# A change to a kernel

A Trainium2 kernel in Tile. Each change is traced through the code before it is run; then its result is given, and at the end why.

## The inputs

From the reference program:

~~~python
D_MODEL = 1024
BATCH = 1
SEQ = 512
DEPTH = 1
D_MIX = D_MODEL
D_CONV = 512
N_CONV_GROUPS = 8
CONV_WIDTH = 3
N_HEADS = 8
HEAD_DIM = 64
D_ATTN = N_HEADS * HEAD_DIM
D_IN = 3 * D_CONV + 3 * D_ATTN
MOBA_BLOCK = 256
MOBA_TOPK = 3
Q_CHUNK = 64
N_GROUPS = 4
EXPERTS_PER_GROUP = 8
N_EXPERTS = N_GROUPS * EXPERTS_PER_GROUP
TOP_K_INNER = 2
D_EXPERT = 512
DISPATCH_BLOCK = 256
PLE_DIM = 256
LN_EPS = 1e-5
DEEPNORM_ALPHA = (2 * DEPTH) ** 0.25
DEEPNORM_BETA = (8 * DEPTH) ** -0.25
kernel_name = "hymba_conv_moba_hmoe_deepnorm"
_drawn_inputs = setup_inputs
def setup_inputs(seed: int = 0) -> dict:
    key = jax.random.key(seed)
    ks = jax.random.split(key, 20)
    f32 = jnp.float32
    nrm = lambda k, shape, sc: jax.random.normal(k, shape, f32) * sc
    L = DEPTH
    return {
        "x": nrm(ks[0], (BATCH, SEQ, D_MODEL), 1.0),
        "p": nrm(ks[1], (DEPTH, BATCH, SEQ, PLE_DIM), 1.0),
        "w_in": nrm(ks[2], (L, D_MODEL, D_IN), D_MODEL ** -0.5),
        "w_conv": nrm(ks[3], (L, CONV_WIDTH, D_CONV), CONV_WIDTH ** -0.5),
        "w_out": nrm(ks[4], (L, D_MIX, D_MODEL), D_MIX ** -0.5 * DEEPNORM_BETA),
        "ln1_g": 1.0 + nrm(ks[5], (L, D_MODEL), 0.02),
        "ln1_b": nrm(ks[6], (L, D_MODEL), 0.02),
        "w_router_g": nrm(ks[7], (L, D_MODEL, N_GROUPS), D_MODEL ** -0.5),
        "b_router_g": nrm(ks[8], (L, N_GROUPS), 0.01),
        "w_router_e": nrm(ks[9], (L, D_MODEL, N_EXPERTS), D_MODEL ** -0.5),
        "b_router_e": nrm(ks[10], (L, N_EXPERTS), 0.01),
        "w_gate": nrm(ks[11], (L, N_EXPERTS, D_MODEL, D_EXPERT), D_MODEL ** -0.5),
        "w_up": nrm(ks[12], (L, N_EXPERTS, D_MODEL, D_EXPERT), D_MODEL ** -0.5),
        "w_down": nrm(ks[13], (L, N_EXPERTS, D_EXPERT, D_MODEL), D_EXPERT ** -0.5 * DEEPNORM_BETA),
        "w_ple_gate": nrm(ks[14], (L, D_MODEL, D_MODEL), D_MODEL ** -0.5),
        "w_ple_proj": nrm(ks[15], (L, PLE_DIM, D_MODEL), PLE_DIM ** -0.5 * DEEPNORM_BETA),
        "ln2_g": 1.0 + nrm(ks[16], (L, D_MODEL), 0.02),
        "ln2_b": nrm(ks[17], (L, D_MODEL), 0.02),
    }
def setup_inputs(seed=0):
    import zlib
    import numpy as np
    out = dict(_drawn_inputs(seed))
    spreads = {}
    factors = {'b_router_g': 21.743, 'b_router_e': 8.0, 'ln2_g': 8.181, 'ln2_b': 8.22}
    for name, (base, spread) in spreads.items():
        noise = np.random.default_rng([zlib.crc32(name.encode()), seed]).standard_normal(out[name].shape)
        drawn = base * np.exp(spread * noise) if base else spread * noise
        out[name] = __import__('jax').numpy.asarray(drawn.astype(out[name].dtype))
    for name, factor in factors.items():
        out[name] = (out[name] * factor).astype(out[name].dtype)
    return out
~~~

## The kernel

This version passes the check below. Parts that the changes do not touch are left out, as marked.

~~~python
from collections import deque
from contextlib import ExitStack
from functools import partial
import concourse.bass as bass
import concourse.tile as tile
from concourse import mybir
from concourse._compat import with_exitstack
F32 = mybir.dt.float32
F32R = mybir.dt.float32r
BF16 = mybir.dt.bfloat16
I32 = mybir.dt.int32
U32 = mybir.dt.uint32
AF = mybir.ActivationFunctionType
ALU = mybir.AluOpType
AX = mybir.AxisListType
P = 128
T = 512
NT = T // P
D = 1024
KD = D // P
NH = 8
HD = 64
NE = 32
EPG = 8
FE = 512
CAP = 64
NBLK = T // CAP
GE = 4
NG = NE // GE
NP = NE // 2
NR = 8 + NE
ALPHA = 2.0 ** 0.25
EPS = 1e-5
NEG = -1.0e30
SEL = 1024.0
N_SLOTS = 23
WARM = 9
AHEAD, AHEAD_R = {}, 1
PLE_EARLY, PLE = 1, {6: 3, 8: 3, 10: 3, 12: 3, 13: 1, 14: 2}
WEIGHTS = [1.5, 0, 1.5, 0] + [3, 1.5] + [0, 1.5, 0]
C_ID = 0
C_TRI = C_ID + P
C_MASK = C_TRI + P
C_IOTA = C_MASK + P
C_EIOTA = C_IOTA + CAP
C_GIOTA = C_EIOTA + NE
C_SMOD = C_GIOTA + NE
C_KEY = C_SMOD + 1
C_KE = C_KEY + (NBLK - 1) * NE
C_KO = C_KE + (NBLK - 1) * NE
C_END = C_KO + (NBLK - 1) * NE
class Big:
    def __init__(self, s, t):
        self.s, self.t = s, t
def quarter(t, i):
    return t[:, i * 512:(i + 1) * 512]
class Slots:
    def __init__(self, pool, n):
        self.pool, self.q, self.n = pool, deque(range(n)), 0
    def take(self, shape, dtype=F32):
        s = self.q.popleft()
        self.n += 1
        return Big(s, self.pool.tile(list(shape), dtype, tag=f"u{s}", name=f"big{self.n}"))
    def give(self, *bigs):
        for b in bigs:
            self.q.append(b.s)
    def left(self):
        return len(self.q)
@with_exitstack
def hybrid_moe_layer_kernel(ctx: ExitStack, tc: tile.TileContext, xT, xtok, pT, w_in, w_conv, w_out, ln1, w_r,
# ... lines 71 to 73 left out
    cpool = ctx.enter_context(tc.tile_pool(name="cpool", bufs=1))
    upool = ctx.enter_context(tc.tile_pool(name="upool", bufs=1))
    spool = ctx.enter_context(tc.tile_pool(name="spool", bufs=2))
    psum = ctx.enter_context(tc.tile_pool(name="psum", bufs=1, space=bass.MemoryType.PSUM))
    slots = Slots(upool, N_SLOTS)
    banks = {"mm": 2, "s": 3, "y": 2, "z": 1}
    def ps(tag):
        return psum.tile([P, 512], F32, tag=tag, name=f"ps_{tag}", bufs=banks[tag])
    def sm(name, shape, dtype=F32, bufs=2):
        return spool.tile(list(shape), dtype, tag=name, name=name, bufs=bufs)
    def split(hi, lo, raw):
        nc.scalar.copy(hi, raw)
        nc.vector.tensor_sub(lo, raw, hi.bitcast(F32))
    def split_parts(hi, lo, raw, n):
        a = hi.t.shape[1] // n
        for i in range(n):
            c = slice(i * a, (i + 1) * a)
            split(hi.t[:, c], lo.t[:, c], raw.t[:, c])
            if i == n - 1:
                slots.give(raw)
            yield
    def mm3(o, ah, al, bh, bl, first, last):
        nc.tensor.matmul(o, ah, bh, start=first, stop=False)
        nc.tensor.matmul(o, ah, bl, start=False, stop=False)
        nc.tensor.matmul(o, al, bh, start=False, stop=last)
# ... lines 99 to 101 left out
    def pump(reserve, ahead=99):
        while queue and slots.left() > reserve and len(loaded) < ahead and queue[0][0] not in closed:
            key, src, shape = queue.popleft()
            b = slots.take(shape)
            if callable(src):
                src(b.t)
            else:
                nc.sync.dma_start(b.t, src)
            loaded[key] = b
    wants, got = deque(), {}
    def claim(key, shape, dtype=F32, urgent=False):
        (wants.appendleft if urgent else wants.append)((key, shape, dtype))
    def serve(all_=True):
        while wants and slots.left():
            key, shape, dtype = wants.popleft()
            got[key] = slots.take(shape, dtype)
        if all_ and not wants:
            pump(0)
    def grab(key):
        if key not in got:
            serve(False)
        return got.pop(key)
    def need(key):
        while key not in loaded:
            pump(slots.left() - 1)
        return loaded.pop(key)
    cs = cpool.tile([P, C_END], F32, name="cs")
    wconv = cpool.tile([P, 4, 3], F32, name="wconv")
    wr = cpool.tile([P, KD, NR], F32, name="wr")
    br = cpool.tile([1, NR], F32, name="br")
    one1 = cpool.tile([1, P], F32, name="one1")
    ident = cs[:, C_ID:C_ID + P]
    iota = cs[:, C_IOTA:C_IOTA + CAP]
    eiota = cs[:, C_EIOTA:C_EIOTA + NE]
    giota = cs[:, C_GIOTA:C_GIOTA + NE]
    smod = cs[:, C_SMOD:C_SMOD + 1]
    identb = cpool.tile([P, P], BF16, name="identb")
    trib = cpool.tile([P, P], BF16, name="trib")
    maskb = cpool.tile([P, P], BF16, name="maskb")
    onesb = cpool.tile([P, P], BF16, name="onesb")
    lnc = cpool.tile([P, 4], F32, name="lnc")
    zerob = cpool.tile([P, P], BF16, name="zerob")
    nc.gpsimd.memset(onesb, 1.0)
    nc.gpsimd.memset(zerob, 0.0)
    nc.gpsimd.memset(one1, 1.0)
    nc.gpsimd.memset(lnc[:, 0:1], EPS)
    nc.gpsimd.memset(lnc[:, 3:4], EPS * D)
    nc.gpsimd.memset(lnc[:, 1:2], -0.5)
    nc.gpsimd.memset(lnc[:, 2:3], -1.0)
    warm = ps("z")
    for _ in range(WARM):
        nc.tensor.matmul(warm, zerob, onesb[:, 0:1].to_broadcast([P, 512]), start=True, stop=True)
# ... lines 154 to 157 left out
    for k, e in first:
        nc.sync.dma_start(xr[k // 4].t[:, k % 4:k % 4 + e - k], xT[:, k:e])
        nc.sync.dma_start(w0.t[:, k:e], w_in[order[0]][:, k:e])
    for c in order[1:]:
        queue.append((("w", c), w_in[c], [P, KD, 256]))
    pump(0, 2)
    nc.sync.dma_start(cs, cst)
    nc.sync.dma_start(wconv, w_conv)
    nc.sync.dma_start(wr, w_r)
    nc.sync.dma_start(br, b_r)
    for j in (2, 3):
        queue.append((("wo", j), w_out[j], [P, 2, D]))
    for j in range(2):
        queue.append((("x", j), xtok[j], [P, 2, D]))
    for j in (0, 1):
        queue.append((("wo", j), w_out[j], [P, 2, D]))
    queue.append((("ln1",), ln1.broadcast_to([P, 2 * D]), [P, 2 * D]))
    def load_half(n, h, q, t):
        for i in range(2):
            nc.sync.dma_start(t[:, i].rearrange("p (a n) -> p a n", a=2),
                              w_e[n, 8 + 2 * q + i][:, :, h * 512:(h + 1) * 512])
    def proj_part(t, c):
        return t[:, 1024 + (c % 2) * 512:1536 + (c % 2) * 512].rearrange("p (k n) -> p k n", k=2)
    def load_proj(t, c):
        nc.sync.dma_start(proj_part(t, c), w_pp[:, :, c * 256:(c + 1) * 256])
    def load_pq(t):
        nc.sync.dma_start(t[:, 0:2 * T].rearrange("p (k n) -> p k n", k=2), pT)
        load_proj(t, 0)
        load_proj(t, 1)
    tasks = {}
    for n in sorted(PLE):
        t = PLE_EARLY + sum(len(v) for v in tasks.values())
        tasks[n] = list(range(t, t + PLE[n]))
# ... lines 191 to 207 left out
    for k, e in first:
        a, b = k // 4, slice(k % 4, k % 4 + e - k)
        split(xh[a].t[:, b], xl[a].t[:, b], xr[a].t[:, b])
        split(wh.t[:, k:e], wl.t[:, k:e], w0.t[:, k:e])
    slots.give(*xr, w0)
    nc.gpsimd.tensor_copy(identb, ident)
    nc.gpsimd.tensor_copy(trib, cs[:, C_TRI:C_TRI + P])
    nc.gpsimd.tensor_copy(maskb, cs[:, C_MASK:C_MASK + P])
    heads = {}
    vt = slots.take([P, NT, FE])
    yah = slots.take([P, 4, T], F32R)
    yal = slots.take([P, 4, T], F32R)
    att = {}
    ybank = {}
    def head_tiles(half):
        u = [slots.take([P, 4 * T], F32R) for _ in range(3)]
        for h in range(4):
            heads[4 * half + h] = [quarter(u[i].t, h) for i in range(3)]
        heads[("u", half)] = u
    def put_q(hp, o):
        for h in range(2):
            r, z = slice(64 * h, 64 * h + 64), slice(64 - 64 * h, 128 - 64 * h)
            q = heads[2 * hp + h][0]
            nc.scalar.activation(q[r], o[r], AF.Copy, scale=HD ** -0.5)
            nc.vector.scalar_tensor_tensor(q[z], o[r], HD ** -0.5, q[r].bitcast(F32), op0=ALU.mult, op1=ALU.subtract)
    def put_k(hp, o):
        for h in range(2):
            r, z = slice(64 * h, 64 * h + 64), slice(64 - 64 * h, 128 - 64 * h)
            _, kh, kl = heads[2 * hp + h]
            nc.scalar.copy(kh[r], o[r])
            nc.scalar.copy(kh[z], o[r])
            nc.vector.tensor_sub(kl[r], o[r], kh[r].bitcast(F32))
            nc.vector.tensor_sub(kl[z], o[r], kh[r].bitcast(F32))
    def att_bufs(n):
        return [quarter(att[n].t, 2 * (n % 2) + h) for h in range(2)]
# ... lines 243 to 262 left out
    def att_turn(n):
        i = n % 4
        for h, p in enumerate(att_bufs(n)):
            t = ps("y")
            for j in range(i + 1):
                nc.tensor.transpose(t[:, j * P:(j + 1) * P], p[:, j * P:(j + 1) * P], ident)
            (nc.scalar.copy if h else nc.vector.tensor_copy)(p[:, 0:(i + 1) * P], t[:, 0:(i + 1) * P])
    def att_values(n):
        hp, i = divmod(n, 4)
        pts = att_bufs(n)
# ... lines 273 to 288 left out
    def att_step(limit):
        a, b, c = pos
        if a < limit:
            att_scores(a)
            pos[0] += 1
        if b < a - 1 or a == limit and b < a:
            att_turn(b)
            pos[1] += 1
        if c < b:
            att_values(c)
            pos[2] += 1
# ... lines 300 to 318 left out
    def load_wo(j):
        raw = need(("wo", j))
        woh[j], wol[j] = slots.take([P, 2, D], F32R), slots.take([P, 2, D], F32R)
        return split_parts(woh[j], wol[j], raw, 2)
    parts = deque()
    def step_pieces(i):
        for _ in range((2, 1, 1, 2)[i]):
            piece()
    def ready_chunk(ci):
        raw = need(("w", order[ci]))
        h, l = slots.take([P, KD, 256], F32R), slots.take([P, KD, 256], F32R)
        ready[ci] = (h, l)
        return split_parts(h, l, raw, 4)
    def piece():
        while parts:
            try:
                return next(parts[0])
            except StopIteration:
                parts.popleft()
# ... lines 338 to 402 left out
    def project(tt, half, yh, yl, js):
        o = ps("mm")
        ts, cs_ = slice(tt * P, (tt + 1) * P), slice(half * 512, (half + 1) * 512)
        for k in range(4):
            j, r = js[k // 2], k % 2
            mm3(o, yh.t[:, k, ts], yl.t[:, k, ts], woh[j].t[:, r, cs_], wol[j].t[:, r, cs_], k == 0, k == 3)
        return o
    xres = [need(("x", j)) for j in range(2)]
    def row(tt, half=None):
        t = xres[tt // 2].t[:, tt % 2]
        return t if half is None else t[:, half * 512:(half + 1) * 512]
    for tt in range(NT):
# ... lines 415 to 422 left out
    def norm(t, st, g, b):
        mv, rs = sm("mv", [P, 2]), sm("rs", [P, 1])
        nc.vector.bn_aggr(mv, st)
        nc.gpsimd.tensor_tensor(rs, mv[:, 1:2], lnc[:, 0:1], op=ALU.add)
        nc.gpsimd.tensor_tensor(rs, rs, lnc[:, 1:2], op=ALU.pow)
        nc.vector.scalar_tensor_tensor(t, t, mv[:, 0:1], g, op0=ALU.subtract, op1=ALU.mult)
        nc.vector.scalar_tensor_tensor(t, t, rs, b, op0=ALU.mult, op1=ALU.add)
# ... lines 430 to 433 left out
    rm = cpool.tile([P, NT, NE], F32, name="rm")
    rmb = cpool.tile([P, NT, NE], BF16, name="rmb")
    mb = cpool.tile([P, NT, NE], BF16, name="mb")
    wtok = cpool.tile([P, NT, NE], F32, name="wtok")
    def mix_row(tt):
        st = sm("st", [P, 2, 6])
        for half in range(2):
            o = project(tt, half, ych, ycl, (0, 1))
            r = row(tt, half)
            nc.vector.tensor_add(r, r, o)
            nc.vector.bn_stats(st[:, half], r)
        norm(row(tt), st, ln1t.t[:, 0:D], ln1t.t[:, D:2 * D])
    def turn_row(tt):
        t = row(tt)
        for q in range(2):
            o = ps("y")
            for k in range(4):
                c = 4 * q + k
                nc.tensor.transpose(o[:, k * P:(k + 1) * P], t[:, c * P:(c + 1) * P], ident)
            (nc.vector.tensor_copy if tt == NT - 1 and q else nc.scalar.copy)(
                x1T[tt // 2].t[:, 4 * q:4 * q + 4, (tt % 2) * P:(tt % 2 + 1) * P], o.rearrange("p (k n) -> p k n", k=4))
        h, l = x1h[tt // 2].t[:, tt % 2], x1l[tt // 2].t[:, tt % 2]
        nc.scalar.copy(h, t)
        nc.gpsimd.tensor_sub(l, t, h.bitcast(F32))
        if tt % 2:
            slots.give(xres[tt // 2])
    def logits(tt):
        o = ps("s")
        hs = [slice(i * CAP, (i + 1) * CAP) for i in range(2)]
        for h in hs:
            nc.tensor.matmul(o[h, 0:NR], one1[:, h], br, start=True, stop=False)
        for k in range(KD):
            for i, h in enumerate(hs):
                c = (tt % 2) * P + i * CAP
                nc.tensor.matmul(o[h, 0:NR], x1T[tt // 2].t[:, k, c:c + CAP], wr[:, k], start=False, stop=(k == KD - 1))
        return o
    wsp = cpool.tile([P, NT, NE, 2], F32R, name="wsp")
    lgs = cpool.tile([P, NT, 4], F32, name="lgs")
    gtop = cpool.tile([P, NT, 8], F32, name="gtop")
    etop = cpool.tile([P, NT, 8], F32, name="etop")
    jf = cpool.tile([P, NT, 2], F32, name="jf")
    m1 = cpool.tile([P, NT, NE], F32, name="m1")
    def route(tt, o):
        i8, gf, le, j8 = sm("i8", [P, 8], U32), sm("gf", [P, 1]), sm("le", [P, NE]), sm("j8", [P, 8], U32)
        nc.vector.max(gtop[:, tt], o[:, 0:8])
        nc.vector.max_index(i8, gtop[:, tt], o[:, 0:8])
        nc.vector.tensor_copy(gf, i8[:, 0:1])
        nc.vector.tensor_scalar(le, giota, gf, NEG, op0=ALU.not_equal, op1=ALU.mult)
        nc.vector.tensor_add(le, le, o[:, 8:NR])
        nc.vector.max(etop[:, tt], le)
        nc.vector.max_index(j8, etop[:, tt], le)
        nc.vector.tensor_copy(jf[:, tt], j8[:, 0:2])
        nc.vector.tensor_scalar(m1[:, tt], eiota, jf[:, tt, 0:1], None, op0=ALU.is_equal)
        nc.vector.scalar_tensor_tensor(mb[:, tt], eiota, jf[:, tt, 1:2], m1[:, tt], op0=ALU.is_equal, op1=ALU.add)
        nc.vector.tensor_copy(lgs[:, tt], o[:, 0:4])
    def token_weights():
# ... lines 490 to 494 left out
        yield
        w2 = sm("w2", [P, 2, NT], bufs=1)
        nc.vector.tensor_reduce(sg, eg, axis=AX.X, op=ALU.add)
        nc.vector.scalar_tensor_tensor(sg, dl, 1.0, sg, op0=ALU.add, op1=ALU.mult)
        nc.vector.reciprocal(w2[:, 0], sg)
        nc.vector.tensor_mul(w2[:, 1], w2[:, 0], dl)
        nc.vector.tensor_sub(wtok, mb, m1)
        nc.vector.tensor_mul(wtok, wtok, w2[:, 1, :, None].to_broadcast([P, NT, NE]))
        nc.vector.tensor_mul(m1, m1, w2[:, 0, :, None].to_broadcast([P, NT, NE]))
        nc.vector.tensor_add(wtok, wtok, m1)
        nc.vector.tensor_copy(wsp[:, :, :, 0], wtok)
        nc.vector.tensor_sub(wsp[:, :, :, 1], wtok, wsp[:, :, :, 0].bitcast(F32))
        yield
    def rank(tt):
        r = ps("s")
        nc.tensor.matmul(r[:, 0:NE], trib, mb[:, tt], start=True, stop=(tt == 0))
        for t2 in range(tt):
            nc.tensor.matmul(r[:, 0:NE], onesb, mb[:, t2], start=False, stop=(t2 == tt - 1))
        nc.vector.scalar_tensor_tensor(rm[:, tt], mb[:, tt], SEL, r[:, 0:NE], op0=ALU.mult, op1=ALU.add)
        nc.vector.tensor_scalar(rmb[:, tt], rm[:, tt], -SEL, None, op0=ALU.add)
    ple = {}
    def halve(key, raw):
        yield (key, 1)
        ple[key] = hi, lo = [grab((key, i)) for i in range(2)]
        yield from split_parts(hi, lo, raw, 2)
    def ple_start():
        for j in range(2):
            for i in range(2):
                claim((("x", j), i), [P, KD, 2 * P], F32R)
            yield from halve(("x", j), x1T[j])
    def ple_chunk(c):
        for i in range(2):
            claim((("pg", c), i), [P, KD, 256], F32R)
        yield (("pg", c), 1)
        yield from halve(("pg", c), ple["raw"] if c == 0 else need(("pg", c)))
    def ple_task(n):
        c, tt = divmod(n, NT)
        if n == 0:
            ple["pq"], ple["raw"] = need(("pq",)), need(("pg", 0))
        pq = ple["pq"].t
        cc, ts = slice(c * 256, (c + 1) * 256), slice((tt % 2) * P, (tt % 2 + 1) * P)
        o = ps("s")
        if n < PLE_EARLY:
            for k in range(KD):
                nc.tensor.matmul(o[:, 0:256], x1T[tt // 2].t[:, k, ts], ple["raw"].t[:, k], start=(k == 0), stop=(k == KD - 1))
                if k % 2:
                    yield 0.9
        else:
            (xh, xl), (gh, gl) = ([b.t for b in ple[key]] for key in (("x", tt // 2), ("pg", c)))
            for k in range(KD):
                mm3(o[:, 0:256], xh[:, k, ts], xl[:, k, ts], gh[:, k], gl[:, k], k == 0, k == KD - 1)
                if k % 2:
                    yield 0.65
        for k in range(2):
            nc.tensor.matmul(o[:, 256:512], pq[:, k * T + tt * P:k * T + (tt + 1) * P], proj_part(pq, c)[:, k],
                             start=(k == 0), stop=(k == 1))
        if tt == 3:
            slots.give(*ple["pg", c])
            if c < 2:
                load_proj(pq, c + 2)
            if c == 3:
                slots.give(ple["pq"], *(b for j in range(2) for b in ple["x", j]))
        yield 0.4
        s = sm("ps", [P, 256])
        nc.scalar.activation(s, o[:, 0:256], AF.Sigmoid)
        nc.vector.tensor_mul(s, s, o[:, 256:512])
        yield 0.01
        r = row(tt)[:, cc]
        nc.gpsimd.tensor_tensor(r, r, s, op=ALU.add)
        yield 0.01
    def gather_piece(xe, pt, k, n):
        o = ps("s")
        for i, (tt, src) in enumerate((tt, s) for tt in range(NT) for s in (x1h, x1l)):
            nc.tensor.matmul(o[:, 0:n], src[tt // 2].t[:, tt % 2, k * P:(k + 1) * P], pt[:, tt],
                             start=(i == 0), stop=(i == 2 * NT - 1))
        (nc.scalar.copy if k % 2 else nc.vector.tensor_copy)(xe[:, k], o[:, 0:n])
    def slot_weights(ws, sel, wcol, n):
        o = ps("z")
        for tt in range(NT):
            nc.tensor.matmul(o[0:n * CAP, 0:2 * n], sel(tt), wcol(tt), start=(tt == 0), stop=(tt == NT - 1))
        for i in range(n):
            r = slice(i * CAP, (i + 1) * CAP)
            nc.vector.tensor_reduce(ws[r, 0:1], o[r, 2 * i:2 * i + 2], axis=AX.X, op=ALU.add)
    pts, xe, wsl = {}, {}, {}
    def select(g, tts=range(NT)):
        if tts[0] == 0:
            xe[g] = grab(("xe", g)) if g else slots.take([P, KD, GE, CAP])
            wsl[g] = [sm("wsl", [P, 1], bufs=6) for _ in range(2)]
            if g % 2 == 0:
                pts[g // 2] = grab(("pts", g)) if g else slots.take([P, NT, 2 * GE, CAP], F32R)
        b = pts[g // 2]
        hs = slice((g % 2) * GE, (g % 2 + 1) * GE)
        for tt in tts:
            nc.vector.tensor_tensor(b.t[:, tt, hs], iota[:, None, :].to_broadcast([P, GE, CAP]),
                                    rm[:, tt, g * GE:(g + 1) * GE, None].to_broadcast([P, GE, CAP]), op=ALU.is_equal)
    def group_weights(g, q):
        b = pts[g // 2]
        r, c = (g % 2) * GE + 2 * q, g * GE + 2 * q
        slot_weights(wsl[g][q], lambda tt: b.t[:, tt, r:r + 2].rearrange("p e s -> p (e s)"),
                     lambda tt: wsp[:, tt, c:c + 2].rearrange("p e h -> p (e h)"), 2)
    def gather_first(tts, banks4=None):
        n = GE * CAP
        o = banks4
        if o is None:
            o = [ps("mm") for _ in range(2)] + [ps("y") for _ in range(2)]
            for b in o:
                nc.tensor.matmul(b, zerob, onesb[:, 0:1].to_broadcast([P, 512]), start=True, stop=False)
        for k in range(KD):
            d = o[k // 2][:, (k % 2) * n:(k % 2 + 1) * n]
            for tt in tts:
                pt = pts[0].t[:, tt, 0:GE].rearrange("p e s -> p (e s)")
                for s in (x1h, x1l):
                    nc.tensor.matmul(d, s[tt // 2].t[:, tt % 2, k * P:(k + 1) * P], pt,
                                     start=False, stop=(k % 2 == 1 and tt == NT - 1 and s is x1l))
            if k % 2 and tts[-1] == NT - 1:
                (nc.scalar.copy if k % 4 == 3 else nc.vector.tensor_copy)(
                    xe[0].t[:, k - 1:k + 1].rearrange("p k e s -> p (k e s)"), o[k // 2])
        return o
    def gather_group(g):
        b = pts[g // 2]
        hs = (g % 2) * GE
        for k in range(KD):
            gather_piece(xe[g].t.rearrange("p k e s -> p k (e s)"),
                         b.t[:, :, hs:hs + GE].rearrange("p t e s -> p t (e s)"), k, GE * CAP)
            if k % 4 == 3:
                group_weights(g, k // 4)
            if k == KD - 1 and g % 2:
                slots.give(pts.pop(g // 2))
            yield 0.9
    def step(gen, n):
        for _ in range(n):
            next(gen, None)
    def until(gen, n):
        for _ in range(n):
            yield next(gen)
    def first_weights():
        for q in range(2):
            group_weights(0, q)
            yield 0.9
    for tt in range(3):
        mix_row(tt)
    turn_row(0)
# ... lines 637 to 641 left out
    for tt in (1, 2):
# ... lines 643 to 650 left out
    for tt in range(3):
# ... lines 652 to 666 left out
    def place(t, cols, n):
        o = ps("s")
        m = n * CAP
        for tt in range(NT):
            for i in range(n):
                nc.tensor.matmul(o[i * CAP:(i + 1) * CAP, tt * P:(tt + 1) * P],
                                 cols(tt)[:, i:i + 1].to_broadcast([P, CAP]), identb, start=True, stop=True)
        nc.vector.tensor_scalar(t[0:m], o[0:m], smod[0:m], None, op0=ALU.is_equal)
    def gate_up(o, k, xs, ws):
        for a in range(2):
            for i, (x, w) in enumerate(zip(xs, ws)):
                nc.tensor.matmul(o[a][i * CAP:(i + 1) * CAP], x, w[:, a * FE:(a + 1) * FE],
                                 start=(k == 0), stop=(k == KD - 1))
    def swiglu(h, o, ws, n):
        m = n * CAP
        nc.scalar.activation(h[0:m], o[0][0:m], AF.Sigmoid)
        nc.vector.tensor_mul(h[0:m], h[0:m], o[0][0:m])
        nc.vector.scalar_tensor_tensor(h[0:m], h[0:m], ws[0:m, 0:1], o[1][0:m], op0=ALU.mult, op1=ALU.mult)
    def turn_hidden(h, n):
        m = n * CAP
        o = ps("z")
        for f in range(4):
            nc.tensor.transpose(o[:, f * m:(f + 1) * m], h[0:m, f * P:(f + 1) * P], ident[0:m, 0:m])
        ht = sm("ht", [P, 4, P], bufs=1)
        nc.scalar.copy(ht[:, :, 0:m], o[:, 0:4 * m].rearrange("p (f n) -> p f n", f=4))
        return ht
    def down(o, f, ht, ws):
        for h in range(2):
            for i, w in enumerate(ws):
                r = slice(i * CAP, (i + 1) * CAP)
                nc.tensor.matmul(o[h][r], ht[:, f, r], w[:, h * 512:(h + 1) * 512], start=(f == 0), stop=(f == 3))
    def halves(y, h):
        return [quarter(y, 2 * h + i) for i in range(2)]
    def split_out(y, o, n):
        m = n * CAP
        nc.scalar.copy(y[0][0:m], o[0:m])
        nc.vector.tensor_sub(y[1][0:m], o[0:m], y[0][0:m].bitcast(F32))
    def scatter(tt, h, pt, y, n, first=False, total=None):
        m = n * CAP
        o = ps("s")
        for i in range(2):
            nc.tensor.matmul(o, pt[0:m, tt * P:(tt + 1) * P], y[i][0:m], start=(i == 0), stop=(i == 1))
        r = row(tt, h)
        if first:
            hs = slice(h * 512, (h + 1) * 512)
            nc.vector.scalar_tensor_tensor(r, x1h[tt // 2].t[:, tt % 2, hs].bitcast(F32), ALPHA, o, op0=ALU.mult,
                                           op1=ALU.add)
            nc.vector.scalar_tensor_tensor(r, x1l[tt // 2].t[:, tt % 2, hs].bitcast(F32), ALPHA, r, op0=ALU.mult,
                                           op1=ALU.add)
        elif total is None:
            nc.vector.tensor_add(r, r, o)
        else:
            nc.vector.scalar_tensor_tensor(r, o, 1.0, r, op0=ALU.mult, op1=ALU.add, accum_out=total)
    keys = cpool.tile([P, NBLK - 1, NE], F32, name="keys")
    nxi = cpool.tile([P, 1], I32, name="nxi")
    def count_blocks():
        cnt = ps("z")
        for tt in range(NT):
            nc.tensor.matmul(cnt[:, 0:NE], onesb, mb[:, tt], start=(tt == 0), stop=(tt == NT - 1))
        for b in range(1, NBLK):
            nc.vector.tensor_scalar(keys[:, b - 1], cnt[:, 0:NE], float(CAP * b), None, op0=ALU.is_gt)
        nx = sm("nx", [P, 1])
        nc.vector.tensor_reduce(nx, keys, axis=AX.XY, op=ALU.add)
        nc.vector.tensor_copy(nxi, nx)
    def overflow():
        nv = nc.values_load(nxi[0:1, 0:1], min_val=0, max_val=2 * T // CAP - 1)
        with tc.If(nv > 0):
            kv = cs[:, C_KEY:C_KEY + (NBLK - 1) * NE].rearrange("p (b e) -> p b e", e=NE)
            ke = cs[:, C_KE:C_KE + (NBLK - 1) * NE].rearrange("p (b e) -> p b e", e=NE)
            ko = cs[:, C_KO:C_KO + (NBLK - 1) * NE].rearrange("p (b e) -> p b e", e=NE)
            nc.vector.tensor_mul(keys, keys, kv)
            own = list(slots.q)
            ws, wb, tb = own[0:3]
            with tc.For_i(0, nv) as _:
                tab = upool.tile([P, 4 * T], F32, tag=f"u{tb}", name="tab")
                top = sm("top", [P, 1])
                hv = quarter(tab, 0)[:, 0:(NBLK - 1) * NE].rearrange("p (b e) -> p b e", e=NE)
                tv = quarter(tab, 0)[:, 256:256 + (NBLK - 1) * NE].rearrange("p (b e) -> p b e", e=NE)
                nc.vector.tensor_reduce(top, keys, axis=AX.XY, op=ALU.max)
# ... lines 746 to 754 left out
                pi = sm("pi", [P, 2], I32)
                nc.vector.tensor_scalar(pi[:, 1:2], ei, 1, None, op0=ALU.bitwise_and)
                nc.vector.tensor_scalar(pi[:, 0:1], ei, 1, None, op0=ALU.logical_shift_right)
                pv = nc.values_load(pi[0:1, 0:1], min_val=0, max_val=NP - 1)
                sv = nc.values_load(pi[0:1, 1:2], min_val=0, max_val=1)
                one, io = sm("one", [P, NE]), sm("io", [P, CAP])
                nc.vector.tensor_scalar(one, eiota, ef, None, op0=ALU.is_equal)
                nc.vector.tensor_scalar(io, iota, of, None, op0=ALU.add)
                tm = quarter(tab, 1)[:, 0:NT * NE].rearrange("p (t e) -> p t e", t=NT)
                rc, wc, rcb = sm("rc", [P, NT]), sm("wc", [P, NT]), sm("rcb", [P, NT], BF16)
                wc2 = sm("wc2", [P, NT, 2], F32R)
                bone = one[:, None, :].to_broadcast([P, NT, NE])
# ... lines 767 to 773 left out
                work = upool.tile([P, 4 * T], F32R, tag=f"u{wb}", name="work")
# ... lines 775 to 785 left out
                for u in range(4):
                    t = upool.tile([P, 2, D], F32, tag=f"u{ws}", name="wo")
# ... lines 788 to 795 left out
                for u in range(2):
                    t = upool.tile([P, 2, D], F32, tag=f"u{ws}", name="wo")
# ... lines 798 to 802 left out
                for half in range(2):
                    split_out(y, o[half], 1)
                    for tt in range(NT):
                        scatter(tt, half, pt, y, 1)
    fills, spare = deque(), [0.0]
    def add(cost, gen, front=False):
        (fills.appendleft if front else fills.append)((cost, gen))
    def fill(share):
        spare[0] += share * sum(c for c, _ in fills)
        while fills and spare[0] > 0:
            c, gen = fills[0]
            try:
                d = next(gen)
                spare[0] -= d
                fills[0] = (max(c - d, 0.01), gen)
            except StopIteration:
                fills.popleft()
        spare[0] = min(spare[0], 1.0)
    def drain():
        while fills:
            for _ in fills.popleft()[1]:
                pass
    chores, lack = deque(), [None]
    def chore():
        while chores and (lack[0] is None or lack[0] in got):
            try:
                lack[0] = next(chores[0])
                return True
            except StopIteration:
                chores.popleft()
        return False
    places = {}
    def place_pair(n):
        places[n] = t = sm("pt", [P, T], F32R, bufs=1)
        place(t, lambda tt: rmb[:, tt, 2 * n:2 * n + 2], 2)
        yield 0.3
    def scatter_pair(n, y, *bufs):
        pt = places.pop(n)
        for tt in range(NT):
            for h in range(2):
                if n == 0 and h == 0 and tt % 2 == 0:
                    xres[tt // 2] = grab(("acc", tt // 2))
                scatter(tt, h, pt, halves(y, h), 2, n == 0)
                if (tt, h) == (NT - 1, 1):
                    slots.give(*bufs)
                yield 0.45
    scat = None
    for n in range(NP):
# ... lines 851 to 853 left out
        def pace():
            w = WEIGHTS[point[0]:]
            if w[0]:
                fill(w[0] / sum(w))
            point[0] += 1
        if n == 2:
            count_blocks()
        if n == NP - 1:
            overflow()
            closed.clear()
            pump(0)
        if n == 0:
            add(1.8, first_weights())
        if scat is not None:
            add(3.6, scat)
        if n == 1:
            add(0.01, early[0])
            if PLE_EARLY > 1:
                add(2.2, early[1])
        add(0.3, place_pair(n))
        ahead = r == AHEAD.get(g, AHEAD_R) and g + 1 < NG
        if ahead:
            claim(("xe", g + 1), [P, KD, GE, CAP])
            if g % 2:
                claim(("pts", g + 1), [P, NT, 2 * GE, CAP], F32R)
        for t in tasks.get(n, []):
            add(3.5, ple_task(t))
        if n + 1 == min(tasks):
            chores.append(ple_start())
            chores.append(ple_chunk(0))
        for t in tasks.get(n + 1, []):
            if t % NT == 0:
                chores.append(ple_chunk(t // NT))
        chore()
        for k in range(KD):
# ... lines 889 to 894 left out
                add(7.7, gather_group(g + 1))
            if k > 0:
                chore()
            if k % 2:
                pace()
        h = sm("hw", [P, FE], bufs=1)
        swiglu(h, o, wsl[g][r], 2)
        pace()
        ht = turn_hidden(h, 2)
# ... lines 904 to 922 left out
        for h in range(2):
            split_out(halves(y.t, h), o[h], 2)
        scat = scatter_pair(n, y.t, y)
        while chore():
            pass
        if r == 1:
            drain()
            slots.give(xe.pop(g))
    n, o, y = NP - 1, [ps("y") for _ in range(2)], slots.take([P, 4 * T], F32R)
    pt = places.pop(n)
    total = sm("total", [P, NT, 2], bufs=1)
    for h in range(2):
# ... lines 935 to 951 left out
    def stats(tt):
        scatter(tt, 1, pt, halves(y.t, 1), 2, total=total[:, tt, 1:2])
        nm, rs = zs[tt] = tuple(sm(f"{v}{tt}", [P, 1], bufs=1) for v in ("nm", "rs"))
        nc.vector.tensor_scalar(nm, total[:, tt, 0:1], total[:, tt, 1:2], -1.0 / D, op0=ALU.add, op1=ALU.mult)
        nc.scalar.activation(sq.t, row(tt), AF.Square, bias=nm, accum_out=rs)
        nc.gpsimd.tensor_tensor(rs, rs, lnc[:, 3:4], op=ALU.add)
        nc.gpsimd.tensor_tensor(rs, rs, lnc[:, 1:2], op=ALU.pow)
        if tt < 2:
            nc.gpsimd.tensor_tensor(nm, nm, rs, op=ALU.mult)
    def scaled(tt):
        nm, rs = zs[tt]
        nc.scalar.activation(row(tt), row(tt), AF.Identity, bias=nm, scale=rs)
    def finish(tt):
        t = row(tt)
        nc.vector.tensor_mul(t, t, g2)
        n = D - 512 * tt
        nc.gpsimd.tensor_tensor(t[:, 0:n], t[:, 0:n], b2[:, 0:n], op=ALU.add)
        nc.sync.dma_start(out[tt * P:(tt + 1) * P, 0:n], t[:, 0:n])
    def centre(tt):
        nc.vector.scalar_tensor_tensor(dev.t[:, tt - 2], row(tt), zs[tt][0], g2, op0=ALU.add, op1=ALU.mult)
    def shift(tt):
        t = dev.t[:, tt - 2]
        for h in range(2):
            c = slice(h * 512, (h + 1) * 512)
            nc.vector.scalar_tensor_tensor(t[:, c], t[:, c], zs[tt][1], b2[:, c], op0=ALU.mult, op1=ALU.add)
            nc.sync.dma_start(out[tt * P:(tt + 1) * P, c], t[:, c])
    for tt in range(3):
# ... lines 979 to 983 left out
    centre(3)
    finish(0)
    shift(2)
    finish(1)
    shift(3)
    nc.vector.tensor_add(row(1, 1), row(1, 1), b2[:, 512:D])
    nc.sync.dma_start(out[P:2 * P, 512:D], row(1, 1))
def _constants(np):
    c = np.zeros((P, C_END), np.float32)
    c[:, C_ID:C_ID + P] = np.eye(P)
    c[:, C_TRI:C_TRI + P] = np.triu(np.ones((P, P)), 1)
    c[:, C_MASK:C_MASK + P] = np.triu(np.ones((P, P)), 1) * NEG
    c[:, C_IOTA:C_IOTA + CAP] = np.arange(CAP) + SEL
    c[:, C_EIOTA:C_EIOTA + NE] = np.arange(NE)
    c[:, C_GIOTA:C_GIOTA + NE] = np.arange(NE) // EPG
    c[:, C_SMOD] = np.arange(P) % CAP
    n = (NBLK - 1) * NE
    c[:, C_KEY:C_KEY + n] = n - np.arange(n)
    c[:, C_KE:C_KE + n] = np.arange(n) % NE
    c[:, C_KO:C_KO + n] = (np.arange(n) // NE + 1) * CAP
    return c
def _layout(np, inputs):
    a = {k: np.asarray(v) for k, v in inputs.items()}
    def rows(m):
        return m.reshape(m.shape[0] // P, P, *m.shape[1:]).swapaxes(0, 1)
# ... lines 1009 to 1030 left out
def kernel(**inputs):
# ... lines 1032 to 1038 left out
    for name, a in _layout(_np, inputs).items():
        a = _np.ascontiguousarray(a)
        arrays[f"in_{name}_dram"] = a
        args.append(nc.dram_tensor(f"in_{name}_dram", a.shape, _mybir.dt.from_np(a.dtype), kind="ExternalInput").ap())
    o = nc.dram_tensor("out_0_dram", (T, D), F32, kind="ExternalOutput").ap()
# ... lines 1044 to 1048 left out
~~~

## The check

Each version is built for the chip and then run in the instruction-level simulator with its race detector on. The run must end, and the outputs must be finite and agree with the reference within bounds. A version can fail by a data race, a semaphore race, a deadlock, NaN or inf, wrong values, a read of memory that it has not written, or a refusal by the build. The simulator fills memory that was never written with NaN and refuses most reads of bytes that still belong to an earlier tile. Tile gives a tile its slot at its first write; tiles of one tag take their slots in the order in which the code first writes them, while other ready work may be reordered; a deadlock over slots is found when the kernel is built.

## Change 1, to the kernel above

~~~diff
--- before.py
+++ after.py
@@ -33,19 +33,20 @@
 EPS = 1e-5
 NEG = -1.0e30
 SEL = 1024.0
-N_SLOTS = 23
+N_SLOTS = 24
 WARM = 9
 AHEAD, AHEAD_R = {}, 1
 PLE_EARLY, PLE = 1, {6: 3, 8: 3, 10: 3, 12: 3, 13: 1, 14: 2}
-WEIGHTS = [1.5, 0, 1.5, 0] + [3, 1.5] + [0, 1.5, 0]
+WEIGHTS = [1.5,0,1.5,0] + [3, 1.5] + [0,1.5,0]
 C_ID = 0
-C_TRI = C_ID + P
-C_MASK = C_TRI + P
-C_IOTA = C_MASK + P
+C_IOTA = C_ID + P
 C_EIOTA = C_IOTA + CAP
 C_GIOTA = C_EIOTA + NE
 C_SMOD = C_GIOTA + NE
-C_KEY = C_SMOD + 1
+C_ALL = C_SMOD + 1
+C_TRI = C_ALL
+C_MASK = C_TRI + P
+C_KEY = C_MASK + P
 C_KE = C_KEY + (NBLK - 1) * NE
 C_KO = C_KE + (NBLK - 1) * NE
 C_END = C_KO + (NBLK - 1) * NE
@@ -125,11 +126,11 @@
         while key not in loaded:
             pump(slots.left() - 1)
         return loaded.pop(key)
-    cs = cpool.tile([P, C_END], F32, name="cs")
+    cs = cpool.tile([P, C_ALL], F32, name="cs")
     wconv = cpool.tile([P, 4, 3], F32, name="wconv")
-    wr = cpool.tile([P, KD, NR], F32, name="wr")
-    br = cpool.tile([1, NR], F32, name="br")
-    one1 = cpool.tile([1, P], F32, name="one1")
+    wr = sm("pt", [P, T], bufs=1)[:, 0:KD * NR].rearrange("p (k n) -> p k n", k=KD)
+    tm = sm("hw", [P, FE], bufs=1)[:, 0:2 * P]
+    br = cpool.tile([P, NR], F32, name="br")
     ident = cs[:, C_ID:C_ID + P]
     iota = cs[:, C_IOTA:C_IOTA + CAP]
     eiota = cs[:, C_EIOTA:C_EIOTA + NE]
@@ -143,7 +144,6 @@
     zerob = cpool.tile([P, P], BF16, name="zerob")
     nc.gpsimd.memset(onesb, 1.0)
     nc.gpsimd.memset(zerob, 0.0)
-    nc.gpsimd.memset(one1, 1.0)
     nc.gpsimd.memset(lnc[:, 0:1], EPS)
     nc.gpsimd.memset(lnc[:, 3:4], EPS * D)
     nc.gpsimd.memset(lnc[:, 1:2], -0.5)
@@ -161,10 +161,11 @@
     for c in order[1:]:
         queue.append((("w", c), w_in[c], [P, KD, 256]))
     pump(0, 2)
-    nc.sync.dma_start(cs, cst)
+    nc.sync.dma_start(cs, cst[:, 0:C_ALL])
+    nc.sync.dma_start(tm, cst[:, C_TRI:C_KEY])
     nc.sync.dma_start(wconv, w_conv)
     nc.sync.dma_start(wr, w_r)
-    nc.sync.dma_start(br, b_r)
+    nc.sync.dma_start(br, b_r.broadcast_to([P, NR]))
     for j in (2, 3):
         queue.append((("wo", j), w_out[j], [P, 2, D]))
     for j in range(2):
@@ -211,8 +212,8 @@
         split(wh.t[:, k:e], wl.t[:, k:e], w0.t[:, k:e])
     slots.give(*xr, w0)
     nc.gpsimd.tensor_copy(identb, ident)
-    nc.gpsimd.tensor_copy(trib, cs[:, C_TRI:C_TRI + P])
-    nc.gpsimd.tensor_copy(maskb, cs[:, C_MASK:C_MASK + P])
+    nc.gpsimd.tensor_copy(trib, tm[:, 0:P])
+    nc.gpsimd.tensor_copy(maskb, tm[:, P:2 * P])
     heads = {}
     vt = slots.take([P, NT, FE])
     yah = slots.take([P, 4, T], F32R)
@@ -434,7 +435,6 @@
     rm = cpool.tile([P, NT, NE], F32, name="rm")
     rmb = cpool.tile([P, NT, NE], BF16, name="rmb")
     mb = cpool.tile([P, NT, NE], BF16, name="mb")
-    wtok = cpool.tile([P, NT, NE], F32, name="wtok")
     def mix_row(tt):
         st = sm("st", [P, 2, 6])
         for half in range(2):
@@ -461,7 +461,7 @@
         o = ps("s")
         hs = [slice(i * CAP, (i + 1) * CAP) for i in range(2)]
         for h in hs:
-            nc.tensor.matmul(o[h, 0:NR], one1[:, h], br, start=True, stop=False)
+            nc.tensor.matmul(o[h, 0:NR], ident[:, h], br, start=True, stop=False)
         for k in range(KD):
             for i, h in enumerate(hs):
                 c = (tt % 2) * P + i * CAP
@@ -472,7 +472,7 @@
     gtop = cpool.tile([P, NT, 8], F32, name="gtop")
     etop = cpool.tile([P, NT, 8], F32, name="etop")
     jf = cpool.tile([P, NT, 2], F32, name="jf")
-    m1 = cpool.tile([P, NT, NE], F32, name="m1")
+    m1 = sm("hw", [P, FE], bufs=1)[:, 0:NT * NE].rearrange("p (t e) -> p t e", t=NT)
     def route(tt, o):
         i8, gf, le, j8 = sm("i8", [P, 8], U32), sm("gf", [P, 1]), sm("le", [P, NE]), sm("j8", [P, 8], U32)
         nc.vector.max(gtop[:, tt], o[:, 0:8])
@@ -498,6 +498,7 @@
         nc.vector.scalar_tensor_tensor(sg, dl, 1.0, sg, op0=ALU.add, op1=ALU.mult)
         nc.vector.reciprocal(w2[:, 0], sg)
         nc.vector.tensor_mul(w2[:, 1], w2[:, 0], dl)
+        wtok = sm("ht", [P, 4, P], bufs=1)[:, 0].rearrange("p (t e) -> p t e", t=NT)
         nc.vector.tensor_sub(wtok, mb, m1)
         nc.vector.tensor_mul(wtok, wtok, w2[:, 1, :, None].to_broadcast([P, NT, NE]))
         nc.vector.tensor_mul(m1, m1, w2[:, 0, :, None].to_broadcast([P, NT, NE]))
@@ -527,6 +528,7 @@
             claim((("pg", c), i), [P, KD, 256], F32R)
         yield (("pg", c), 1)
         yield from halve(("pg", c), ple["raw"] if c == 0 else need(("pg", c)))
+    held_bank = [False]
     def ple_task(n):
         c, tt = divmod(n, NT)
         if n == 0:
@@ -540,6 +542,7 @@
                 if k % 2:
                     yield 0.9
         else:
+            held_bank[0] = True
             (xh, xl), (gh, gl) = ([b.t for b in ple[key]] for key in (("x", tt // 2), ("pg", c)))
             for k in range(KD):
                 mm3(o[:, 0:256], xh[:, k, ts], xl[:, k, ts], gh[:, k], gl[:, k], k == 0, k == KD - 1)
@@ -555,10 +558,11 @@
             if c == 3:
                 slots.give(ple["pq"], *(b for j in range(2) for b in ple["x", j]))
         yield 0.4
-        s = sm("ps", [P, 256])
+        s = sm("ps", [P, 256], bufs=1)
         nc.scalar.activation(s, o[:, 0:256], AF.Sigmoid)
         nc.vector.tensor_mul(s, s, o[:, 256:512])
-        yield 0.01
+        held_bank[0] = False
+        yield 0.2
         r = row(tt)[:, cc]
         nc.gpsimd.tensor_tensor(r, r, s, op=ALU.add)
         yield 0.01
@@ -587,11 +591,25 @@
         for tt in tts:
             nc.vector.tensor_tensor(b.t[:, tt, hs], iota[:, None, :].to_broadcast([P, GE, CAP]),
                                     rm[:, tt, g * GE:(g + 1) * GE, None].to_broadcast([P, GE, CAP]), op=ALU.is_equal)
-    def group_weights(g, q):
-        b = pts[g // 2]
-        r, c = (g % 2) * GE + 2 * q, g * GE + 2 * q
-        slot_weights(wsl[g][q], lambda tt: b.t[:, tt, r:r + 2].rearrange("p e s -> p (e s)"),
-                     lambda tt: wsp[:, tt, c:c + 2].rearrange("p e h -> p (e h)"), 2)
+    def group_weights(g):
+        b, n = pts[g // 2], GE * CAP
+        hs = slice((g % 2) * GE, (g % 2 + 1) * GE)
+        o = ps("z")
+        for tt in range(NT):
+            nc.tensor.matmul(o[0:2 * GE, 0:n], wsp[:, tt, g * GE:(g + 1) * GE].rearrange("p e h -> p (e h)"),
+                             b.t[:, tt, hs].rearrange("p e s -> p (e s)"), start=(tt == 0), stop=(tt == NT - 1))
+        wr_ = sm("w8", [P, 256], bufs=1)
+        nc.scalar.copy(wr_[0:2 * GE, 0:n], o[0:2 * GE, 0:n])
+        yield 0.45
+        o = ps("z")
+        for q in range(2):
+            nc.tensor.transpose(o[:, q * 2 * GE:(q + 1) * 2 * GE], wr_[0:2 * GE, q * P:(q + 1) * P],
+                                ident[0:2 * GE, 0:2 * GE])
+        for q in range(2):
+            for i in range(2):
+                r, c = slice(i * CAP, (i + 1) * CAP), q * 2 * GE + 2 * (2 * q + i)
+                nc.vector.tensor_reduce(wsl[g][q][r, 0:1], o[r, c:c + 2], axis=AX.X, op=ALU.add)
+        yield 0.05
     def gather_first(tts, banks4=None):
         n = GE * CAP
         o = banks4
@@ -616,21 +634,17 @@
         for k in range(KD):
             gather_piece(xe[g].t.rearrange("p k e s -> p k (e s)"),
                          b.t[:, :, hs:hs + GE].rearrange("p t e s -> p t (e s)"), k, GE * CAP)
-            if k % 4 == 3:
-                group_weights(g, k // 4)
-            if k == KD - 1 and g % 2:
-                slots.give(pts.pop(g // 2))
             yield 0.9
+        for d in group_weights(g):
+            yield d
+        if g % 2:
+            slots.give(pts.pop(g // 2))
     def step(gen, n):
         for _ in range(n):
             next(gen, None)
     def until(gen, n):
         for _ in range(n):
             yield next(gen)
-    def first_weights():
-        for q in range(2):
-            group_weights(0, q)
-            yield 0.9
     for tt in range(3):
         mix_row(tt)
     turn_row(0)
@@ -717,26 +731,35 @@
             nc.vector.tensor_add(r, r, o)
         else:
             nc.vector.scalar_tensor_tensor(r, o, 1.0, r, op0=ALU.mult, op1=ALU.add, accum_out=total)
-    keys = cpool.tile([P, NBLK - 1, NE], F32, name="keys")
+    cnt = cpool.tile([P, NE], F32, name="cnt")
     nxi = cpool.tile([P, 1], I32, name="nxi")
+    def find_blocks(keys):
+        for b in range(1, NBLK):
+            nc.vector.tensor_scalar(keys[:, b - 1], cnt, float(CAP * b), None, op0=ALU.is_gt)
     def count_blocks():
-        cnt = ps("z")
+        o = ps("z")
         for tt in range(NT):
-            nc.tensor.matmul(cnt[:, 0:NE], onesb, mb[:, tt], start=(tt == 0), stop=(tt == NT - 1))
-        for b in range(1, NBLK):
-            nc.vector.tensor_scalar(keys[:, b - 1], cnt[:, 0:NE], float(CAP * b), None, op0=ALU.is_gt)
+            nc.tensor.matmul(o[:, 0:NE], onesb, mb[:, tt], start=(tt == 0), stop=(tt == NT - 1))
+        nc.vector.tensor_copy(cnt, o[:, 0:NE])
+        keys = sm("hw", [P, FE], bufs=1)[:, 0:(NBLK - 1) * NE].rearrange("p (b e) -> p b e", e=NE)
+        find_blocks(keys)
         nx = sm("nx", [P, 1])
         nc.vector.tensor_reduce(nx, keys, axis=AX.XY, op=ALU.add)
         nc.vector.tensor_copy(nxi, nx)
     def overflow():
         nv = nc.values_load(nxi[0:1, 0:1], min_val=0, max_val=2 * T // CAP - 1)
         with tc.If(nv > 0):
-            kv = cs[:, C_KEY:C_KEY + (NBLK - 1) * NE].rearrange("p (b e) -> p b e", e=NE)
-            ke = cs[:, C_KE:C_KE + (NBLK - 1) * NE].rearrange("p (b e) -> p b e", e=NE)
-            ko = cs[:, C_KO:C_KO + (NBLK - 1) * NE].rearrange("p (b e) -> p b e", e=NE)
+            own = list(slots.q)
+            ws, wb, tb, kb = own[0:4]
+            kt = upool.tile([P, 4 * T], F32, tag=f"u{kb}", name="kt")
+            n = (NBLK - 1) * NE
+            nc.sync.dma_start(kt[:, 0:3 * n], cst[:, C_KEY:C_END])
+            kv, ke, ko, keys = (kt[:, i * n:(i + 1) * n].rearrange("p (b e) -> p b e", e=NE) for i in range(4))
+            find_blocks(keys)
             nc.vector.tensor_mul(keys, keys, kv)
-            own = list(slots.q)
-            ws, wb, tb = own[0:3]
+            wtok = kt[:, 1024:1024 + NT * NE].rearrange("p (t e) -> p t e", t=NT)
+            nc.vector.tensor_add(wtok, wsp[:, :, :, 0].bitcast(F32), wsp[:, :, :, 1].bitcast(F32))
+            one, io = kt[:, 1536:1536 + NE], kt[:, 1600:1600 + CAP]
             with tc.For_i(0, nv) as _:
                 tab = upool.tile([P, 4 * T], F32, tag=f"u{tb}", name="tab")
                 top = sm("top", [P, 1])
@@ -757,7 +780,6 @@
                 nc.vector.tensor_scalar(pi[:, 0:1], ei, 1, None, op0=ALU.logical_shift_right)
                 pv = nc.values_load(pi[0:1, 0:1], min_val=0, max_val=NP - 1)
                 sv = nc.values_load(pi[0:1, 1:2], min_val=0, max_val=1)
-                one, io = sm("one", [P, NE]), sm("io", [P, CAP])
                 nc.vector.tensor_scalar(one, eiota, ef, None, op0=ALU.is_equal)
                 nc.vector.tensor_scalar(io, iota, of, None, op0=ALU.add)
                 tm = quarter(tab, 1)[:, 0:NT * NE].rearrange("p (t e) -> p t e", t=NT)
@@ -804,24 +826,34 @@
                     split_out(y, o[half], 1)
                     for tt in range(NT):
                         scatter(tt, half, pt, y, 1)
-    fills, spare = deque(), [0.0]
-    def add(cost, gen, front=False):
-        (fills.appendleft if front else fills.append)((cost, gen))
+    lanes, done, spare = (deque(), deque()), [0.0, 0.0], [0.0]
+    def add(cost, gen, lane=1):
+        lanes[lane].append((cost, gen))
+    def rest(lane):
+        return sum(c for c, _ in lanes[lane])
+    def advance(lane):
+        c, gen = lanes[lane][0]
+        try:
+            d = next(gen)
+            lanes[lane][0] = (max(c - d, 0.01), gen)
+            done[lane] += d
+            return d
+        except StopIteration:
+            lanes[lane].popleft()
+            return 0.0
+    def any_piece():
+        if held_bank[0]:
+            return advance(1)
+        share = [done[i] / (done[i] + rest(i)) if lanes[i] else 2.0 for i in range(2)]
+        return advance(0 if share[0] <= share[1] else 1)
     def fill(share):
-        spare[0] += share * sum(c for c, _ in fills)
-        while fills and spare[0] > 0:
-            c, gen = fills[0]
-            try:
-                d = next(gen)
-                spare[0] -= d
-                fills[0] = (max(c - d, 0.01), gen)
-            except StopIteration:
-                fills.popleft()
+        spare[0] += share * (rest(0) + rest(1))
+        while (lanes[0] or lanes[1]) and spare[0] > 0:
+            spare[0] -= any_piece()
         spare[0] = min(spare[0], 1.0)
     def drain():
-        while fills:
-            for _ in fills.popleft()[1]:
-                pass
+        while lanes[0] or lanes[1]:
+            any_piece()
     chores, lack = deque(), [None]
     def chore():
         while chores and (lack[0] is None or lack[0] in got):
@@ -863,14 +895,15 @@
             closed.clear()
             pump(0)
         if n == 0:
-            add(1.8, first_weights())
+            add(0.5, group_weights(0))
         if scat is not None:
-            add(3.6, scat)
+            add(3.6, scat, 0)
         if n == 1:
             add(0.01, early[0])
             if PLE_EARLY > 1:
                 add(2.2, early[1])
-        add(0.3, place_pair(n))
+        add(0.3, place_pair(n), 0)
+        done[:] = [0.0, 0.0]
         ahead = r == AHEAD.get(g, AHEAD_R) and g + 1 < NG
         if ahead:
             claim(("xe", g + 1), [P, KD, GE, CAP])
@@ -925,6 +958,8 @@
         scat = scatter_pair(n, y.t, y)
         while chore():
             pass
+        if n == NP - 2:
+            drain()
         if r == 1:
             drain()
             slots.give(xe.pop(g))
~~~

### Trace

1. The diff, in order.
 - `N_SLOTS` 23 to 24. `WEIGHTS` only respaced. Constant columns reordered; `cs` keeps only `C_ALL` columns.
 - `wr` moves to tag `pt`, `tm` to tag `hw`; `br` becomes [P, NR], `one1` goes; loads follow.
 - `trib` and `maskb` copy from `tm`.
 - `wtok` moves to tag `ht`, `m1` to tag `hw`. Bias matmul uses `ident[:, h]`.
 - `held_bank` added; `ps` gets `bufs=1`; a yield becomes 0.2.
 - `group_weights(g)` becomes a two-piece generator on two `z` tiles plus tag `w8`; `gather_group` runs it last; `first_weights` removed.
 - `keys` replaced by `cnt`; `overflow` takes a fourth slot, `kt`.
 - `fills` becomes two `lanes` with `any_piece`; `scat` and `place_pair` go to lane 0; a `drain()` at `n == NP - 2`.

2. Constants. `C_TRI = C_ALL` and `C_KEY = C_MASK + P`, so `cst[:, C_TRI:C_KEY]` is 256 columns, as `tm` is. `_constants` writes by the same names. `kt[:, 0:3 * n]` with n = 224 receives `cst[:, C_KEY:C_END]`, 672 columns; `keys` is columns 672 to 896, `wtok` 1024 to 1152, `one` from 1536 to 1568, `io` from 1600 to 1664. Nothing overlaps in 2048 columns.

3. Bias. Is `ident[:, h]` against a broadcast `br` right? Output row m is the sum over k of ident[k, h0+m] * br[k, n], which is br[h0+m, n], the bias in every row. K is 128 for both operands, M is 64. Closed by that sum.

4. Shared tags with one buffer. `wr` takes 8*40 = 320 of 512 columns in `pt`; its readers are `logits`, and the next `pt` tile is written by `place_pair(0)` in the main loop. Tag `hw`: `tm`, then `m1`, then h of n = 0, h of n = 1, then `keys` at n = 2. The last reads of `m1` are in `token_weights`, whose result `wsp` the weights matmul of n = 0 needs. `wtok` writes 128 columns of `ht`, read into `wsp` before `turn_hidden` of n = 0. These successions hold on the printed lines; the exact stepping of `token_weights` is left out.

5. `overflow` slots. `own[0:4]` needs four free slots where three sufficed with 23; one slot was added, and `pump` stops at a key in `closed`. `wtok` is rebuilt as the sum of the two `wsp` halves, hi plus the remainder. No fault shows there.

6. New `group_weights`. First matmul: `wsp` [128, 8] stationary, selector [128, 256] moving, output 8 partitions by 256 columns. The copy goes to `w8`; two transposes of [8, 128] give [128, 8] at columns 0 to 8 and 8 to 16. For q, i, the columns are q*8 + 2*(2q+i), expert 2q+i of the group, two halves. Rows i*64 to i*64+64 are that expert's slots. The arithmetic is right.

7. Lane order for `xres`. Could `early[0]` add to `row(0)` before `scatter` of pair 0 has set it? At n = 1 `done` is reset to [0, 0], and the tie `share[0] <= share[1]` picks lane 0. A spent `place_pair(0)` entry returns 0.0, so lane 0 is picked again, and piece (0, 0) of `scat` grabs the accumulator and writes half 0. `early[0]` adds columns 0 to 256 of that half afterwards. That is ordered.

8. When are the weights of group 0 written? `wsl[0]` is two tiles made by `select` with `sm("wsl", ...)`; `select` writes nothing to them. Their only printed writer is the `tensor_reduce` in the second piece of `group_weights(0)`. The reader is `swiglu(h, o, wsl[g][r], 2)`, which for n = 0 reads `ws[0:m, 0:1]` of `wsl[0][0]`. Must the second piece be traced before that line?

9. The old order. At n = 0 `fills` held `first_weights` 1.8, then `place_pair` 0.3. The pace at k = 1 gives 1.5/9 * 2.1 = 0.35 > 0, so the first piece ran: `group_weights(0, 0)` wrote `wsl[0][0]` before `swiglu`. The second piece was needed only at n = 1.

10. The new order at n = 0. `add(0.5, group_weights(0))` goes to lane 1, `add(0.3, place_pair(0), 0)` to lane 0; `scat` is None; `tasks` has no key 0 (its keys start at 6); `ahead` is false since r = 0 and `AHEAD_R` is 1, so the gather is not added. Paces come at k = 1, 3, 5, 7, consuming the weights 1.5, 0, 1.5, 0.
 - k = 1: spare = (1.5/9) * 0.8 = 0.133. `any_piece`: shares 0 and 0, tie, lane 0. `place_pair(0)` yields 0.3; spare = -0.167. Lane 0's entry is left at 0.01.
 - k = 3: weight 0, no `fill`.
 - k = 5: the remaining weights sum to 7.5, share 0.2; rest = 0.01 + 0.5; spare = -0.167 + 0.102 = -0.065. The `while` does not run.
 - k = 7: weight 0.
 Then `swiglu` is traced. `group_weights(0)` has not been started even once.

11. Is there another way in? `drain()` comes only at `n == NP - 2` or r == 1, after `swiglu`. `chore()` steps only `chores`. The pace after `swiglu` adds 0.5 * 0.51 = 0.255, spare 0.190, and starts lane 1's first piece (0.45), spare -0.26; the later paces add 0.03 and 0.06. The piece with the reduces thus runs in n = 1. The left-out lines around 851 and 889 are unchanged by the diff, and the printed `add` calls account for the lanes.

12. Consequence. The `scalar_tensor_tensor` in `swiglu` takes as its per-partition scalar a tile that no earlier instruction writes. Tile orders reads after writes it has already traced, so the later reduce cannot feed this read; it would come after it. Those bytes are unwritten, or still another tile's. For n = 1, `wsl[0][1]` is written in that iteration's early paces, and for g >= 1 the `drain()` at r == 1 finishes `gather_group` first; only pair 0 is hit.

13. Remaining places. `held_bank` blocks lane 0 while a PLE task holds an `s` bank, and it is cleared by that task's own piece; lane 1 cannot be empty meanwhile. The shares never divide by zero, since each entry costs at least 0.01.

14. Weighing. The layout moves, the bias, the lane order and the overflow hold on the printed lines. The read of `wsl[0][0]` ahead of its only writer follows from the pace arithmetic and holds on every schedule. The forecast is a refused read of memory never written; NaN in the output is the lesser alternative.

Verdict before the run: it reads memory that it has not written, or goes out of bounds (chance of passing: 6 in 100).

### Result

The version read memory that it had not written, or went out of bounds.

~~~text
RuntimeError: Attempt to read data for sbuf tensor wsl_2160 (id: 199) accessed memory that's uninitialized
~~~

## Trying a fix

Steps 8 to 12 already found this fault: the refused tile `wsl_2160` (id 199) carries the name `wsl` and is, by that account, `wsl[0][0]`. A repair must trace both pieces of `group_weights(0)` before the first `swiglu`, whatever the pacing, and after `wsp` is written.

~~~diff
--- before.py
+++ after.py
@@ -931,4 +931,6 @@
             if k % 2:
                 pace()
+        if n == 0:
+            drain()
         h = sm("hw", [P, FE], bufs=1)
         swiglu(h, o, wsl[g][r], 2)
~~~

At `n == 0` the lanes hold only `place_pair(0)` and `group_weights(0)`, so `drain()` traces the reduces before `swiglu`. Both `z` tiles are read before `turn_hidden` takes the single bank, and at `n == 1` the tie still picks lane 0, ahead of `early[0]`. The remaining risk is a fault the first one hid: the shared tags `hw`, `pt` and `ht`, or the four slots in `overflow`, whose lines are partly left out. Chance of passing: 83 in 100.

The patched version passed the check.

The run confirms that tracing both pieces of `group_weights(0)` ahead of the first `swiglu` removes the refused read; the patched version was not run on a chip. `drain()` at `n == 0` cures the fault by placing writer before reader. It gives up the pacing of the group's two pieces among that iteration's matmuls, and would also finish anything else in the lanes. No other printed place needs the mend.

## Why change 1 failed

The rule is that the piece which writes a tile has to be traced before the line that reads it: Tile records reads and writes as the code traces them, so a read does not wait for a write that is traced later. The message bears this out. In the passing kernel `first_weights` stood first in `fills`, and 0.35 at k = 1 started its first piece, which wrote `wsl[0][0]`. A chip would be harmed too (not run): by the code, `swiglu` would scale pair 0 by whatever bytes lay there.

The trace in hindsight. The trace's forecast of a refused read was right. Step 10 decided it, and its numbers recount: 0.133, −0.167, 0.102, −0.065. Step 11's 0.255, 0.190 and −0.26 also hold. Step 13 is too wide: "`held_bank` blocks lane 0 while a PLE task holds an `s` bank". Only the `else` branch sets it to True; the task with n = 0, below `PLE_EARLY` = 1, takes its `s` tile and never sets `held_bank` to True. The outcome does not depend on this. Step 14's doubt between a refused read and NaN is settled by the message. Step 4 left the stepping of `token_weights` open, and step 11 rested partly on unprinted lines; the results contradict neither.

To carry over. When generators move into a cost-paced scheduler with lanes, run the budget by hand, first for the first iteration and then for any other whose reader no `drain()` precedes, and check that the piece writing a tile is stepped before the line that reads it.
